# A change to a kernel

A Trainium2 kernel in raw Bass. Each change is traced through the code before it is run; then its result is given, and at the end why.

## The inputs

From the reference program:

~~~python
D_MODEL = 2048
BATCH = 1
SEQ = 256
DEPTH = 1
GRID_W = 64
CTX_LEN = 256
D_MIX = D_MODEL
HEAD_DIM = 128
D_ATTN = D_MIX // 2
N_Q_HEADS = D_ATTN // HEAD_DIM
N_KV_HEADS = 2
Q_PER_KV = N_Q_HEADS // N_KV_HEADS
D_KV = N_KV_HEADS * HEAD_DIM
WINDOW = 128
BLOCK = 128
D_GMLP = D_MIX // 4
N_GMLP_HEADS = D_GMLP // HEAD_DIM
GMLP_CHUNK = 128
D_CONV = D_MIX - D_ATTN - D_GMLP
CONV_WIDTH = 31
Q_END = D_ATTN
K_END = Q_END + D_KV
V_END = K_END + D_KV
G_END = V_END + 2 * D_GMLP
D_IN = G_END + 2 * D_CONV
N_EXPERTS = 16
N_EXPERT_GROUPS = 4
EXPERTS_PER_GROUP = N_EXPERTS // N_EXPERT_GROUPS
TOP_K = 2
D_EXPERT = 1024
ROPE_THETA = 10000.0
EPS = 1e-6
NEG_INF = -1e30
kernel_name = 'hybrid_parallel_heads_dit_block'
_drawn_inputs = setup_inputs
def setup_inputs(seed: int = 0) -> dict:
    key = jax.random.key(seed)
    ks = jax.random.split(key, 26)
    f32 = jnp.float32
    D = D_MODEL
    def nrm(k, shape, s):
        return jax.random.normal(k, shape, f32) * s
    return {
        'x': nrm(ks[0], (BATCH, SEQ, D), 1.0),
        'c': nrm(ks[1], (BATCH, D), 1.0),
        'ctx': nrm(ks[2], (BATCH, CTX_LEN, D), 1.0),
        'c_ctx': nrm(ks[3], (D,), 1.0),
        'w_mod': nrm(ks[4], (DEPTH, D, 6 * D), 0.5 * D ** -0.5),
        'b_mod': nrm(ks[5], (DEPTH, 6 * D), 0.02),
        'norm_mix_g': 1.0 + nrm(ks[6], (DEPTH, D), 0.02),
        'norm_ffn_g': 1.0 + nrm(ks[7], (DEPTH, D), 0.02),
        'w_in': nrm(ks[8], (DEPTH, D, D_IN), D ** -0.5),
        'w_out': nrm(ks[9], (DEPTH, D_MIX, D), D_MIX ** -0.5),
        'q_norm_g': 1.0 + nrm(ks[10], (DEPTH, HEAD_DIM), 0.02),
        'k_norm_g': 1.0 + nrm(ks[11], (DEPTH, HEAD_DIM), 0.02),
        'attn_sink': nrm(ks[12], (DEPTH, N_Q_HEADS), 0.5),
        'gmlp_ln_g': 1.0 + nrm(ks[13], (DEPTH, D_GMLP), 0.02),
        'gmlp_ln_b': nrm(ks[14], (DEPTH, D_GMLP), 0.02),
        'gmlp_w_s': nrm(ks[15], (DEPTH, N_GMLP_HEADS, GMLP_CHUNK, GMLP_CHUNK), GMLP_CHUNK ** -0.5),
        'gmlp_b_s': 1.0 + nrm(ks[16], (DEPTH, N_GMLP_HEADS, GMLP_CHUNK), 0.02),
        'conv_w': nrm(ks[17], (DEPTH, CONV_WIDTH, D_CONV), CONV_WIDTH ** -0.5),
        'conv_b': nrm(ks[18], (DEPTH, D_CONV), 0.02),
        'conv_ln_g': 1.0 + nrm(ks[19], (DEPTH, D_CONV), 0.02),
        'conv_ln_b': nrm(ks[20], (DEPTH, D_CONV), 0.02),
        'w_router': nrm(ks[21], (D, N_EXPERTS), D ** -0.5),
        'router_bias': nrm(ks[22], (N_EXPERTS,), 0.01),
        'w_gate': nrm(ks[23], (DEPTH, N_EXPERTS, D, D_EXPERT), D ** -0.5),
        'w_up': nrm(ks[24], (DEPTH, N_EXPERTS, D, D_EXPERT), D ** -0.5),
        'w_down': nrm(ks[25], (DEPTH, N_EXPERTS, D_EXPERT, D), D_EXPERT ** -0.5),
    }
def setup_inputs(seed=0):
    import zlib
    import numpy as np
    out = dict(_drawn_inputs(seed))
    spreads = {}
    factors = {'norm_mix_g': 5.218,
     'q_norm_g': 24.207,
     'k_norm_g': 25.789,
     'attn_sink': 8.0,
     'gmlp_ln_g': 33.024,
     'gmlp_ln_b': 34.322,
     'gmlp_b_s': 32.171,
     'conv_b': 64.0,
     'conv_ln_g': 200.0,
     'conv_ln_b': 64.0,
     'norm_ffn_g': 8.0,
     'router_bias': 7.804}
    for name, (base, spread) in spreads.items():
        noise = np.random.default_rng([zlib.crc32(name.encode()), seed]).standard_normal(out[name].shape)
        drawn = base * np.exp(spread * noise) if base else spread * noise
        out[name] = __import__('jax').numpy.asarray(drawn.astype(out[name].dtype))
    for name, factor in factors.items():
        out[name] = (out[name] * factor).astype(out[name].dtype)
    return out
~~~

## The kernel

This version passes the check below. Parts that the changes do not touch are left out, as marked.

~~~python
from contextlib import ExitStack
import numpy as np
import concourse.bass as bass
from concourse import mybir
F32 = mybir.dt.float32
I32 = mybir.dt.int32
ALU = mybir.AluOpType
ACT = mybir.ActivationFunctionType
AX = mybir.AxisListType
P = 128
D = 2048
KT = D // P
SEQ = 256
TT = SEQ // P
HD = 128
NH, NKV = 8, 2
GRID_W = 64
CW = 31
PAD = CW // 2
NE, NG, EPG = 16, 4, 4
FE = 1024
EPS = 1e-6
BIG = 1e30
N = 512
SLOTS = 8
CH = 2048
BASE, REST = 64, 32
BLK = BASE + REST
NBLK = -(-SEQ // BLK)
CAND = NBLK * NE
JOBS = NE + (2 * SEQ - NE) // BLK + 1
JCH = 24
GROUPS = [("a", 2560), ("g", 3072), ("kv", 1024), ("q0", 0), ("q1", 512), ("v", 2048), ("u", 1536)]
# ... lines 34 to 37 left out
    def some_mods(upto):
        nonlocal m
        while m < min(upto, len(mods)):
            seq.append(mods[m])
            m += 1
            if mods[m - 1][2] == KT - 1 and mods[m - 1][1] != 2:
                pending.append(("ext", mods[m - 1][1], 0))
    after = {
        (KV_, 3): [("convsum",)], (Q0_, 0): [("convsq",)],
        (Q0_, 1): [("kT",)], (Q1_, 0): [("qT", 0)], (V_, 1): [("qT", 1)],
        (U_, 3): [("spatial",)],
    }
# ... lines 50 to 84 left out
SCHEDULE = make_schedule()
CHUNK_STEPS = [("mod", p, k) for p in (0, 1) for k in range(KT)] + [
    s for s in SCHEDULE if s[0] in ("mod", "wout") or (s[0] == "win" and s[2] % 2 == 0)]
NPRE = len(CHUNK_STEPS)
NUMBER = {s: n for n, s in enumerate(CHUNK_STEPS)}
def constants():
# ... lines 91 to 95 left out
    col = np.tile(np.arange(GRID_W, dtype=f), rows)
# ... lines 97 to 103 left out
    one = np.ones((P, 1))
    t = {
        "ident": p == c,
        "before": p < c,
        "mask0": np.where(c <= p, 0, -BIG),
        "mask1": np.where(c >= p, 0, -BIG),
        "slots": one * np.arange(BLK)[None],
        "base2": one * (c % BASE),
        "rest4": one * (BASE + c % REST),
        "jobno": one * np.arange(JOBS)[None],
        "sel": (p == 32 * (np.arange(8) // 2)[None] + (np.arange(8) % 2)[None]),
        "spread": (p == 32 * (np.arange(N) // P)[None]),
# ... lines 116 to 128 left out
CONST_AT, ALL_COLS, _ = constants()
CONST_COLS = CONST_AT["cos"][0]
def build(nc, x, c, ctx, c_ctx, w_mod, b_mod, norm_mix_g, norm_ffn_g, w_in, w_out, q_norm_g, k_norm_g,
          attn_sink, gmlp_ln_g, gmlp_ln_b, gmlp_w_s, gmlp_b_s, conv_w, conv_b, conv_ln_g, conv_ln_b,
          w_router, router_bias, w_gate, w_up, w_down, consts, out):
    with ExitStack() as stack:
        def sb(name, shape, dt=F32):
            return stack.enter_context(nc.sbuf_tensor(name, shape, dt))
        def sem(name):
            return stack.enter_context(nc.semaphore(name))
# ... lines 139 to 141 left out
        nT_all = sb("nT_all", [P, KT * 2 * SEQ])
# ... lines 143 to 162 left out
        rs_tok = sb("rs_tok", [P, 2 * TT])
        rope = sb("rope", [P, 4, TT, HD])
        work = sb("work", [P, 1024])
        heads = sb("heads", [P, 1024])
        yT = sb("yT", [P, 4, SEQ + 2 * PAD])
        bufA = sb("bufA", [P, 1024])
        bufB = sb("bufB", [P, 1024])
# ... lines 170 to 175 left out
        rrow = sb("rrow", [1, NE])
        def k_(name):
            at, n = CONST_AT[name]
            if at >= CONST_COLS:
                return heads[:, at - CONST_COLS:at - CONST_COLS + n]
            return const[:, at:at + n]
        ident, ones = k_("ident"), k_("ones")
# ... lines 183 to 186 left out
        tail = TT * D
        def part(buf, at, n):
            return buf[:, at:at + n]
        xg = part(nT_all, tail, KT * BLK).rearrange("p (k s) -> p k s", k=KT)
        osb = [part(nT_all, tail + 1536, 1024), part(nT_all, tail + 2560, 512)]
        sT = [part(nT_all, tail + 3072 + 256 * i, 256).rearrange("p (t n) -> p t n", t=TT) for i in range(2)]
        hT = [part(nT_all, tail + 3584, 512), part(bufA, 0, 256)]
        silu_g = [part(work, 0, 512), part(bufA, 256, 256)]
        hidden = [part(work, 512, 512), part(bufA, 512, 256)]
        oh_in = part(bufB, 0, TT * BLK).rearrange("p (t s) -> p t s", t=TT)
        oh_out = [part(bufB, 256 + 256 * i, 256).rearrange("p (t s) -> p t s", t=TT) for i in range(2)]
        w_s = work[:, 0:N].rearrange("p (h q) -> p h q", h=4)
        conv_rows = work[0:CW + 1, N:2 * N]
        bc = probs[:].rearrange("p t n -> p (t n)")[:, 0:3 * SEQ].rearrange("p (i t) -> p i t", i=3)
# ... lines 201 to 205 left out
        job = yT_flat[:, 768:768 + 4 * JOBS].rearrange("p (i t j) -> p i t j", i=2, t=TT)
# ... lines 207 to 216 left out
        ps = stack.enter_context(nc.psum_tensor("ps", [P, 8, N], F32))
        Z = [ps[:, i, :] for i in range(4)]
        S = [ps[:, 4, :], ps[:, 5, :]]
        T, M = ps[:, 6, :], ps[:, 7, :]
        Gb, Ub, Db = [ps[:, 0, :], ps[:, 1, 0:256]], [ps[:, 2, :], ps[:, 3, 0:256]], [ps[:, 4:6, :], ps[:, 6, :]]
        Xb, Yb = ps[:, 0:4, :], ps[:, 4:8, :]
        pair = {A_: 0, G_: 2, KV_: 0, Q0_: 2, Q1_: 0, V_: 2, U_: 0}
        rows_in, const_in, tok_in, bias_in, misc_in = (sem(s) for s in (
            "rows_in", "const_in", "tok_in", "bias_in", "misc_in"))
        landed = [sem(f"landed{i}") for i in range(SLOTS)]
        slot_free = sem("slot_free")
# ... lines 228 to 255 left out
        oh_ready, gathered, xg_ready, silu_saved, hidden_ready = (sem(s) for s in (
            "oh_ready", "gathered", "xg_ready", "silu_saved", "hidden_ready"))
        ehT_done, ehT_saved, o_act, o_dve, scattered, summed = (sem(s) for s in (
            "ehT_done", "ehT_saved", "o_act", "o_dve", "scattered", "summed"))
        out_ready, out_sent = sem("out_ready"), sem("out_sent")
        dve_step = sem("dve_step")
        block = stack.enter_context(nc.Block())
        def slot(n):
            return ring[:, n % SLOTS, :]
        def used_chunk(n):
            return SLOTS + n + 1
        def used(g):
            return used_chunk(NUMBER["win", g, 6])
        def used_out(g):
            return used_chunk(NUMBER["wout", g, 3])
        dve_count = [0]
        def link(ins):
            dve_count[0] += 1
            ins.then_inc(dve_step, 1)
            nc.vector.wait_ge(dve_step, dve_count[0])
        @block.sync
        def _(sp):
            for n, (kind, a, b) in enumerate(CHUNK_STEPS):
                sp.wait_ge(slot_free, n + 1)
                if kind == "mod":
                    dst, src = slot(n), w_mod[b * P:(b + 1) * P, a * D:(a + 1) * D]
                else:
                    w, col = (w_in, GROUPS[a][1]) if kind == "win" else (w_out, a * N)
                    q = b // 2 if kind == "win" else b
                    dst = slot(n).rearrange("p (k n) -> p k n", k=4)
                    src = w[q * 4 * P:(q + 1) * 4 * P, col:col + N].rearrange("(k p) n -> p k n", p=P)
                sp.dma_start(dst, src).then_inc(landed[n % SLOTS], 16)
            sp.wait_ge(table_ready, 1)
            jobs = sp.value_load(n_i[0:1, 2 * JOBS:2 * JOBS + 1], min_val=1, max_val=JOBS - 1)
            with sp.Fori(0, jobs) as j:
                e = sp.value_load(n_i[0:1, bass.ds(j, 1)], min_val=0, max_val=NE - 1)
                for i in range(JCH):
                    n = NPRE + i
                    sp.wait_ge(slot_free, j * JCH + (n + 1))
                    if i < 16:
                        w = (w_gate if i < 8 else w_up)[bass.ds(e, 1)].rearrange("e k f -> (e k) f")
                        src = w[(i % 8) * 2 * P:(i % 8 + 1) * 2 * P, :].rearrange("(k p) f -> p k f", p=P)
                        dst = slot(n).rearrange("p (k f) -> p k f", k=2)
                    else:
                        w = w_down[bass.ds(e, 1)].rearrange("e k f -> (e k) f")
                        src, dst = w[(i - 16) * P:(i - 15) * P, :], slot(n)
                    sp.dma_start(dst, src).then_inc(landed[n % SLOTS], 16)
            for q in range(4):
                sp.wait_ge(out_ready, q + 1)
                t, h = q // 2, q % 2
                sp.dma_start(out[t * P:(t + 1) * P, h * 1024:(h + 1) * 1024],
                             tokens[:, t, h * 1024:(h + 1) * 1024]).then_inc(out_sent, 16)
            sp.wait_ge(out_sent, 64)
        @block.gpsimd
        def _(pool):
            pool.memset(silu_c[:], 0.0).then_inc(zeroed, 1)
            pool.memset(mod_bias[:], 0.0).then_inc(zeroed, 1)
            pool.memset(yT[:], 0.0).then_inc(zeroed, 1)
            pool.memset(small[:, 63:64], 0.0).then_inc(slot_free, SLOTS)
            pool.memset(small[:, 62:63], 0.0).then_inc(modcol_saved, 1)
            pool.memset(small[:, 61:62], 0.0).then_inc(summed, 4)
            pool.wait_ge(scale_done, 1)
            for k in range(KT):
                pool.tensor_scalar(nT[:, k, SEQ:2 * SEQ], nT[:, k, SEQ:2 * SEQ], scale_mix[:, k, 1:2],
                                   modcol[:, 0, k, 1:2], ALU.mult, ALU.add).then_inc(nC_ready, 1)
            pool.wait_ge(slot_free, used(U_))
            pool.memset(nT_all[:, 0:TT * D], 0.0).then_inc(y_zeroed, 1)
        @block.tensor
        def _(pe):
            pe.wait_ge(const_in, 16)
            pe.wait_ge(rows_in, 16 * 7)
            pe.transpose(S[0][:, 0:76], rows[:], ident[0:76, 0:76]).then_inc(rowsT_done, 1)
            pe.wait_ge(misc_in, 16 * 11)
            for q in range(4):
# ... lines 330 to 342 left out
            def mod_products(n, k):
                for i in range(4):
                    mm = pe.matmul(M[32 * i:32 * i + 32, :], silu_c[:, k, :], slot(n)[:, i * N:(i + 1) * N],
                                   start=(k == 0), stop=(k == KT - 1))
                mm.then_inc(slot_free, 1)
            def add_bias(bias):
                pe.matmul(M, ident, bias, start=False, stop=True, skip_group_check=True).then_inc(mod_done, 1)
            def to_columns():
                for q in range(4):
                    mm = pe.matmul(M[:, 8 * q:8 * q + 8], modrow[:, q * P:(q + 1) * P], k_("sel"),
                                   start=True, stop=True)
                mm.then_inc(ext_done, 1)
# ... lines 355 to 366 left out
            for step in SCHEDULE:
# ... lines 368 to 521 left out
                elif kind == "wout":
# ... lines 523 to 536 left out
                    for i in range(4):
                        k = 4 * c4 + i
                        w = slot(n).rearrange("p (k n) -> p k n", k=4)[:, i, :]
                        for t in range(TT):
                            mm = pe.matmul(Z[b + t], mixT[:, k, t * P:(t + 1) * P], w,
                                           start=(k == 0), stop=(k == KT - 1))
                    mm.then_inc(slot_free, 1)
                elif kind == "hT":
                    g = step[1]
# ... lines 546 to 556 left out
                elif kind == "route":
# ... lines 558 to 593 left out
                    else:
# ... lines 595 to 602 left out
                        pe.matmul(S[1][0:1, 256 + JOBS:256 + 2 * JOBS], vcol[:, 2:3], onehot_j[:],
                                  start=True, stop=True).then_inc(table_done, 1)
            for i in range(4):
                pe.wait_ge(mod_saved, 6) if i == 0 else pe.wait_ge(bcast_saved, 4 + i)
                pe.matmul(M, k_("spread")[:, i * P:(i + 1) * P], modrow[:], start=True, stop=True) \
                    .then_inc(bcast_done, 1)
            pe.wait_ge(bcast_saved, 8)
            def gather():
                for k in range(KT):
                    for t in range(TT):
                        mm = pe.matmul(Xb[:, k // 4, (k % 4) * BLK:(k % 4 + 1) * BLK],
                                       tokens[:, t, k * P:(k + 1) * P], oh_in[:, t, :],
                                       start=(t == 0), stop=(t == TT - 1))
                mm.then_inc(gathered, 1)
            def experts(j, wide):
                def arrived(i):
                    n = NPRE + i
                    pe.wait_ge(landed[n % SLOTS], j * (16 * JCH // SLOTS) + 16 * (n // SLOTS + 1))
                    return slot(n)
                pe.wait_ge(xg_ready, j + 1)
                pe.wait_ge(summed, j * 4 + 4)
                for m, out_b in ((0, Gb), (1, Ub)):
                    for i in range(8):
                        w = arrived(8 * m + i).rearrange("p (k f) -> p k f", k=2)
# ... lines 627 to 631 left out
                        for kk in range(2 * wide):
                            k = 2 * i + kk
                            for f in range(4):
                                mm = pe.matmul(out_b[1][REST * f:REST * (f + 1), :], xg[:, k, BASE:BLK],
                                               w[:, kk, f * 256:(f + 1) * 256], start=(k == 0), stop=(k == KT - 1))
                        mm.then_inc(slot_free, 1)
                pe.wait_ge(hidden_ready, j + 1)
                for i in range(1 + wide):
                    for q in range(4 // (i + 1)):
                        pe.transpose(Gb[i][:, q * P:(q + 1) * P], hidden[i][:, q * P:(q + 1) * P], ident)
                    for t in range(TT):
                        mm = pe.transpose(Ub[i][:, t * P:(t + 1) * P], oh_out[i][:, t, :], ident)
                mm.then_inc(ehT_done, 1)
                pe.wait_ge(ehT_saved, j + 1)
                for i in range(8):
                    w = arrived(16 + i)
                    for q in (0, 2, 1, 3):
                        mm = pe.matmul(Db[0][BASE * (q // 2):BASE * (q // 2 + 1), q % 2, :],
                                       hT[0][:, (i % 4) * P + BASE * (i // 4):(i % 4) * P + BASE * (i // 4 + 1)],
                                       w[:, q * N:(q + 1) * N], start=(i == 0), stop=(i == 7))
                    for q in range(4 * wide):
                        mm = pe.matmul(Db[1][REST * q:REST * (q + 1), :],
                                       hT[1][:, (i % 2) * P + REST * (i // 2):(i % 2) * P + REST * (i // 2 + 1)],
                                       w[:, q * N:(q + 1) * N], start=(i == 0), stop=(i == 7))
                    mm.then_inc(slot_free, 1)
                pe.wait_ge(oh_ready, j + 2)
                gather()
                pe.wait_ge(o_act, j + 1)
                pe.wait_ge(o_dve, j + 1)
                for t in range(TT):
                    for q in (0, 2, 1, 3):
                        if t == 1 and q in (0, 2):
                            pe.wait_ge(summed, j * 4 + (5 + q // 2))
                        mm = pe.matmul(Yb[:, q, :], sT[0][BASE * (q // 2):BASE * (q // 2 + 1), t, :],
                                       osb[0][BASE * (q // 2):BASE * (q // 2 + 1), (q % 2) * N:(q % 2 + 1) * N],
                                       start=True, stop=not wide)
                    for q in range(4 * wide):
                        mm = pe.matmul(Yb[:, q, :], sT[1][REST * q:REST * (q + 1), t, :],
                                       osb[1][REST * q:REST * (q + 1), :], start=False, stop=True)
                    mm.then_inc(scattered, 1)
            pe.wait_ge(table_ready, 1)
            jobs = pe.value_load(n_i[0:1, 2 * JOBS:2 * JOBS + 1], min_val=1, max_val=JOBS - 1)
            pe.wait_ge(oh_ready, 1)
            gather()
            with pe.Fori(0, jobs) as j:
                wide = pe.value_load(n_i[0:1, bass.ds(j + JOBS, 1)], min_val=0, max_val=1)
                with pe.If(wide):
# ... lines 679 to 682 left out
        def _(act):
# ... lines 684 to 709 left out
            act.wait_ge(setupT_done, 1)
            copy(w_sT[:].rearrange("p h q -> p (h q)"), T).then_inc(wsT_saved, 1)
            act.wait_ge(tok_in, 16 * 4)
            for t in range(2 * TT):
# ... lines 714 to 720 left out
            def save_mod(idx):
                act.wait_ge(mod_done, idx + 1)
                copy(modrow[:], M).then_inc(mod_saved, 1)
            def save_columns(idx, p):
                act.wait_ge(ext_done, idx + 1)
                copy(modcol[:, p, :, :].rearrange("p (i q) r -> p q i r", i=4),
                     M[:, 0:32].rearrange("p (q i r) -> p q i r", q=4, i=4)).then_inc(modcol_saved, 1)
            for idx in range(2):
                save_mod(idx)
                save_columns(idx, idx)
            act.wait_ge(slot_free, used(A_))
            copy(bufA[:], ps[:, 0:2, :]).then_inc(a_saved, 1)
            act.wait_ge(slot_free, used(G_))
            act.activation(bufB[:], ps[:, 2:4, :], ACT.Sigmoid).then_inc(g_saved, 1)
            save_mod(2)
            save_columns(2, 3)
            def squares(idx, bank):
                if idx:
                    act.wait_ge(rope_done, idx)
                act.activation(work[:].rearrange("p (t n) -> p t n", t=TT), ps[:, bank:bank + 2, :], ACT.Square) \
                    .then_inc(sq_saved, 1)
            act.wait_ge(slot_free, used(KV_))
            w4 = work[:].rearrange("p (t n) -> p t n", t=2 * TT)
            act.activation(w4[:, 0:2], ps[:, 0:2, 0:SEQ], ACT.Square)
            act.activation(w4[:, 2:4], ps[:, 4:6, 0:SEQ], ACT.Square).then_inc(sq_saved, 1)
            copy(vtok[:, 0:2], ps[:, 0:2, SEQ:N]).then_inc(v_saved, 1)
            copy(vtok[:, 2:4], ps[:, 4:6, SEQ:N]).then_inc(v_saved, 1)
# ... lines 748 to 763 left out
            def exps(h):
                act.wait_ge(neg_max, h + 1)
                if h:
                    act.wait_ge(pT_done, 2 * h)
                for t in range(TT):
                    act.activation(probs[:, t, :], S[t], ACT.Exp, bias=small[:, 2 + t:3 + t], scale=HD ** -0.5,
                                   accum_out=small[:, 4 + t:5 + t]).then_inc(exp_done, 1)
                for t in range(TT):
                    act.activation(small[:, 6 + t:7 + t], sink[:, h:h + 1], ACT.Exp, bias=small[:, 2 + t:3 + t]) \
                        .then_inc(exp_done, 1)
            def save_pT(h):
                if h:
                    act.wait_ge(pv_done, h)
                for t in range(TT):
                    act.wait_ge(pT_done, 2 * h + t + 1)
                    copy(probsT[:, :, t * P:(t + 1) * P], (S[0] if t else T).rearrange("p (k t) -> p k t", k=4)) \
                        .then_inc(pT1_saved if t else pT0_saved, 1)
            def save_pv(h):
                act.wait_ge(pv_done, h + 1)
                copy(mixT[:, h, :], S[1][:, 0:SEQ]).then_inc(pv_saved, 1)
            for h in range(NH):
                if h == 2:
                    act.wait_ge(slot_free, used(Q1_))
                    squares(2, 0)
                exps(h)
# ... lines 789 to 797 left out
                save_pv(h)
            act.wait_ge(slot_free, used(V_))
            act.wait_ge(csq_done, 1)
            act.activation(bufA[:], ps[:, 2:4, :], ACT.Gelu_apprx_tanh).then_inc(gelu_v, 1)
            save_mod(4)
            act.wait_ge(slot_free, used(U_))
            act.activation(bufB[:], ps[:, 0:2, :], ACT.Gelu_apprx_tanh).then_inc(gelu_u, 1)
            for i in range(4):
                act.wait_ge(bcast_done, i + 1)
                copy(gate_b[:, i * N:(i + 1) * N], M).then_inc(bcast_saved, 1)
            act.wait_ge(gatedT_done, 1)
            for t in range(TT):
# ... lines 810 to 825 left out
            for i in range(4):
                act.wait_ge(bcast_done, 5 + i)
                copy(gate_b[:, i * N:(i + 1) * N], M).then_inc(bcast_saved, 1)
            act.wait_ge(table_ready, 1)
            jobs = act.value_load(n_i[0:1, 2 * JOBS:2 * JOBS + 1], min_val=1, max_val=JOBS - 1)
            def save_tokens():
                for k in range(KT):
                    last = act.activation(xg[:, k, :], Xb[:, k // 4, (k % 4) * BLK:(k % 4 + 1) * BLK], ACT.Identity,
                                          bias=modcol[:, 3, k, 0:1], scale=scale_ffn[:, k:k + 1])
                last.then_inc(xg_ready, 1)
            def job_evac(j, wide):
                act.wait_ge(slot_free, j * JCH + used_chunk(NPRE + 7))
                for i in range(1 + wide):
                    last = act.activation(silu_g[i], Gb[i], ACT.Silu)
                last.then_inc(silu_saved, 1)
                act.wait_ge(ehT_done, j + 1)
                for i in range(1 + wide):
                    copy(hT[i], Gb[i])
                    last = copy(sT[i].rearrange("p t n -> p (t n)"), Ub[i][:, 0:SEQ])
                last.then_inc(ehT_saved, 1)
                act.wait_ge(slot_free, j * JCH + used_chunk(NPRE + 23))
                last = copy(osb[0][:, 0:N], Db[0][:, 0, :])
                if wide:
                    last = copy(osb[1], Db[1])
                last.then_inc(o_act, 1)
            act.wait_ge(gathered, 1)
            save_tokens()
            with act.Fori(0, jobs) as j:
                wide = act.value_load(n_i[0:1, bass.ds(j + JOBS, 1)], min_val=0, max_val=1)
                with act.If(wide):
                    job_evac(j, True)
                with act.Else():
                    job_evac(j, False)
                act.wait_ge(gathered, j + 2)
                save_tokens()
        @block.vector
        def _(dve):
            tt, ts, stt = nc.vector.tensor_tensor, nc.vector.tensor_scalar, nc.vector.scalar_tensor_tensor
            def rsqrt(y, v, tmp):
                link(ts(y.bitcast(I32), v.bitcast(I32), 1, None, ALU.logical_shift_right))
                link(ts(y.bitcast(I32), y.bitcast(I32), -1.0, float(0x5F3759DF), ALU.mult, ALU.add))
                for _ in range(3):
                    link(tt(tmp, y, y, ALU.mult))
                    link(tt(tmp, tmp, v, ALU.mult))
                    link(ts(tmp, tmp, -0.5, 1.5, ALU.mult, ALU.add))
                    link(tt(y, y, tmp, ALU.mult))
            def bcast(ap, shape):
                return ap.broadcast_to(shape)
            dve.wait_ge(silu_done, 1)
            nc.vector.tensor_copy(cols[:], S[0][:, 32:76]).then_inc(cols_saved, 1)
            dve.wait_ge(setupT_done, 1)
            nc.vector.tensor_copy(conv_cols[:], S[1][:, 0:P].rearrange("p (q n) -> p q n", q=4)) \
# ... lines 878 to 889 left out
            for t in range(2 * TT):
                if t >= 2:
                    dve.wait_ge(tokT_done, 4 * (t - 1))
                ts(early[:, t % 2, :], tokens[:, t, :], rs_tok[:, t:t + 1], None, ALU.mult).then_inc(scaled, 1)
                if t:
                    for q in (0, 2):
# ... lines 896 to 915 left out
            for tap in range(CW):
                for q in range(4):
                    if tap:
                        dve.wait_ge(dve_step, dve_count[0] - 3)
                        ins = stt(acc[:, q, :], yT[:, q, tap:tap + SEQ], conv_cols[:, q, tap:tap + 1],
                                  acc[:, q, :], ALU.mult, ALU.add)
                    else:
                        ins = ts(acc[:, q, :], yT[:, q, 0:SEQ], conv_cols[:, q, 0:1],
                                 conv_cols[:, q, CW:CW + 1], ALU.mult, ALU.add)
                    ins.then_inc(dve_step, 1)
                    dve_count[0] += 1
            dve.wait_ge(dve_step, dve_count[0])
            ts(small[:, 32:33], small[:, 63:64], 1.0, None, ALU.mult).then_inc(conv_done, 1)
            dve.wait_ge(csum_done, 1)
            link(ts(bc[:, 0, :], T[:, 0:SEQ], 1.0 / N, None, ALU.mult))
            tt(acc, acc, bc[:, 0:1, :].broadcast_to([P, 4, SEQ]), ALU.subtract).then_inc(centred, 1)
            dve.wait_ge(centred, 1)
            def head_norm(idx):
                dve.wait_ge(sq_saved, idx + 1)
                link(nc.vector.tensor_reduce(ss[:], work[:].rearrange("p (h d) -> p h d", h=8), AX.X, ALU.add))
                link(ts(ss[:], ss[:], 1.0 / HD, EPS, ALU.mult, ALU.add))
                rsqrt(stat[:], ss[:], small[:, 8:16])
            def rotate(z, at, n_heads, table, t):
                shape = [P, n_heads, 64]
                zh = z.rearrange("p (h d) -> p h d", d=HD)
                o = heads[:, at:at + n_heads * HD].rearrange("p (h d) -> p h d", d=HD)
                w = work[:, at:at + n_heads * HD].rearrange("p (h d) -> p h d", d=HD)
                last = tt(o, zh, rope[:, table, t:t + 1, :].broadcast_to([P, n_heads, HD]), ALU.mult)
                for a, b in ((0, 64), (64, 0)):
                    last = tt(w[:, :, a:a + 64], zh[:, :, b:b + 64],
                              rope[:, table + 1, t:t + 1, a:a + 64].broadcast_to(shape), ALU.mult)
                return last
            def finish_heads(n):
                link(tt(heads[:, 0:n], heads[:, 0:n], work[:, 0:n], ALU.add))
                tt(heads[:].rearrange("p (h d) -> p h d", d=HD), heads[:].rearrange("p (h d) -> p h d", d=HD),
                   stat[:].unsqueeze(2).broadcast_to([P, 8, HD]), ALU.mult).then_inc(rope_done, 1)
# ... lines 952 to 966 left out
            def q_heads(idx, bank):
                head_norm(idx)
                dve.wait_ge(headT_done, idx)
                for t in range(TT):
                    last = rotate(ps[:, bank + t, :], t * N, 4, 0, t)
                    if t == 0:
                        link(last)
                last.then_inc(qk_read, 1)
                dve.wait_ge(qk_read, idx + 1)
                finish_heads(1024)
# ... lines 977 to 1039 left out
            def g8(i):
                return rt[:, i].rearrange("p t e -> p (t e)")[:, 0:16].rearrange("p (g a) -> p g a", a=2)
            def g1(i):
                return rt[:, i].rearrange("p t e -> p (t e)")[:, 0:8]
# ... lines 1044 to 1051 left out
            def first_max(values, numbers, n, mx, eq, low, hot):
                shape = [P, TT, n]
                link(nc.vector.tensor_reduce(mx, values, AX.X, ALU.max))
                link(tt(eq, values, mx.unsqueeze(2).broadcast_to(shape), ALU.is_equal))
                link(tt(eq, eq, numbers.unsqueeze(1).broadcast_to(shape), ALU.mult))
                link(nc.vector.tensor_reduce(low, eq, AX.X, ALU.min))
                link(tt(hot, numbers.unsqueeze(1).broadcast_to(shape), low.unsqueeze(2).broadcast_to(shape),
                        ALU.is_equal))
# ... lines 1060 to 1086 left out
            link(ts(vcol[:, 2:3], T[0:CAND, 128:129], k_("blk_lo")[0:CAND, :], float(BASE),
                    ALU.subtract, ALU.is_gt))
            ts(vcol[:, 0:1], T[0:CAND, 128:129], k_("blk_lo")[0:CAND, :], None, ALU.is_gt).then_inc(count_saved, 1)
            link(tt(pos, pos, mask, ALU.mult))
            link(ts(pos, pos, -1.0, None, ALU.add))
# ... lines 1092 to 1104 left out
            dve.wait_ge(candT_done, 1)
            nc.vector.tensor_copy(candT.rearrange("c t i p -> c (t i p)"), S[0][0:CAND, :]).then_inc(table_oh, 1)
            dve.wait_ge(table_done, 1)
            link(nc.vector.tensor_copy(job.rearrange("p i t j -> p (i t j)"), S[1][:, 0:4 * JOBS]))
            nc.vector.tensor_copy(n_i[:, 0:2 * JOBS], S[1][0:1, 256:256 + 2 * JOBS]).then_inc(table_ready, 1)
            dve.wait_ge(table_ready, 1)
            def one_hots(j):
                for t in range(TT):
                    ts(oh_in[:, t, :], k_("slots"), job[:, 0, t, bass.ds(j, 1)], rs_tok[:, t:t + 1],
                       ALU.is_equal, ALU.mult)
                for i, table in enumerate(("base2", "rest4")):
                    for t in range(TT):
                        last = ts(oh_out[i][:, t, :], k_(table), job[:, 0, t, bass.ds(j, 1)],
                                  job[:, 1, t, bass.ds(j, 1)], ALU.is_equal, ALU.mult)
                last.then_inc(oh_ready, 1)
            def hidden_product(j, wide):
                dve.wait_ge(silu_saved, j + 1)
                dve.wait_ge(slot_free, j * JCH + used_chunk(NPRE + 15))
                for i in range(1 + wide):
                    last = tt(hidden[i], silu_g[i], Ub[i], ALU.mult)
                last.then_inc(hidden_ready, 1)
            jobs = dve.value_load(n_i[0:1, 2 * JOBS:2 * JOBS + 1], min_val=1, max_val=JOBS - 1)
            one_hots(0)
            dve.wait_ge(y_zeroed, 1)
            with dve.Fori(0, jobs) as j:
                wide = dve.value_load(n_i[0:1, bass.ds(j + JOBS, 1)], min_val=0, max_val=1)
                with dve.If(wide):
                    hidden_product(j, True)
                with dve.Else():
                    hidden_product(j, False)
                dve.wait_ge(ehT_done, j + 1)
                one_hots(j + 1)
                dve.wait_ge(slot_free, j * JCH + used_chunk(NPRE + 23))
                nc.vector.tensor_copy(osb[0][:, N:2 * N], Db[0][:, 1, :]).then_inc(o_dve, 1)
                for t in range(TT):
                    dve.wait_ge(scattered, j * 2 + (t + 1))
                    for h in range(2):
                        y = yacc[:, t, h, :]
                        tt(y, Yb[:, 2 * h:2 * h + 2, :].rearrange("p a n -> p (a n)"), y, ALU.add) \
                            .then_inc(summed, 1)
            dve.wait_ge(summed, jobs * 4 + 4)
            dve.wait_ge(bcast_saved, 8)
            for q in range(4):
# ... lines 1148 to 1152 left out
INPUTS = ["x", "c", "ctx", "c_ctx", "w_mod", "b_mod", "norm_mix_g", "norm_ffn_g", "w_in", "w_out",
          "q_norm_g", "k_norm_g", "attn_sink", "gmlp_ln_g", "gmlp_ln_b", "gmlp_w_s", "gmlp_b_s", "conv_w",
          "conv_b", "conv_ln_g", "conv_ln_b", "w_router", "router_bias", "w_gate", "w_up", "w_down"]
SHAPES = {"x": (SEQ, D), "ctx": (SEQ, D), "c": (16, P), "c_ctx": (16, P), "norm_mix_g": (16, P),
# ... lines 1157 to 1162 left out
def kernel(**inputs):
# ... lines 1164 to 1167 left out
    for name in INPUTS:
        a = np.ascontiguousarray(inputs[name]).reshape(SHAPES[name])
        arrays[name + "_dram"] = a
        args.append(nc.dram_tensor(name + "_dram", a.shape, F32, kind="ExternalInput").ap())
    _, _, tables = constants()
    table = np.concatenate([np.broadcast_to(v, (P, v.shape[1])) for v in tables.values()], 1).astype(np.float32)
    arrays["tables_dram"] = np.ascontiguousarray(table)
    args.append(nc.dram_tensor("tables_dram", table.shape, F32, kind="ExternalInput").ap())
    out = nc.dram_tensor("out_dram", (SEQ, D), F32, kind="ExternalOutput").ap()
# ... lines 1177 to 1180 left out
~~~

## The check

Each version is built for the chip and then run in the instruction-level simulator with its race detector on. The run must end, and the outputs must be finite and agree with the reference within bounds. A version can fail by a data race, a semaphore race, a deadlock, NaN or inf, wrong values, a read of memory that it has not written, or a refusal by the build. The simulator fills memory that was never written with NaN and refuses most reads of bytes that still belong to an earlier tile.

## Change 1, to the kernel above

~~~diff
--- before.py
+++ after.py
@@ -108,8 +108,6 @@
         "mask0": np.where(c <= p, 0, -BIG),
         "mask1": np.where(c >= p, 0, -BIG),
         "slots": one * np.arange(BLK)[None],
-        "base2": one * (c % BASE),
-        "rest4": one * (BASE + c % REST),
         "jobno": one * np.arange(JOBS)[None],
         "sel": (p == 32 * (np.arange(8) // 2)[None] + (np.arange(8) % 2)[None]),
         "spread": (p == 32 * (np.arange(N) // P)[None]),
@@ -188,13 +186,13 @@
         def part(buf, at, n):
             return buf[:, at:at + n]
         xg = part(nT_all, tail, KT * BLK).rearrange("p (k s) -> p k s", k=KT)
-        osb = [part(nT_all, tail + 1536, 1024), part(nT_all, tail + 2560, 512)]
-        sT = [part(nT_all, tail + 3072 + 256 * i, 256).rearrange("p (t n) -> p t n", t=TT) for i in range(2)]
-        hT = [part(nT_all, tail + 3584, 512), part(bufA, 0, 256)]
-        silu_g = [part(work, 0, 512), part(bufA, 256, 256)]
-        hidden = [part(work, 512, 512), part(bufA, 512, 256)]
+        outs = part(nT_all, tail + 1536, D)
+        spread_T = part(nT_all, tail + 3584, 256).rearrange("p (t n) -> p t n", t=TT)
+        hT = [part(bufA, 0, 512), part(nT_all, tail + 3840, 256)]
+        silu_g = [part(work, 0, 512), part(bufA, 512, 256)]
+        hidden = [part(work, 512, 512), part(bufA, 768, 256)]
         oh_in = part(bufB, 0, TT * BLK).rearrange("p (t s) -> p t s", t=TT)
-        oh_out = [part(bufB, 256 + 256 * i, 256).rearrange("p (t s) -> p t s", t=TT) for i in range(2)]
+        oh_out = part(bufB, 256, TT * BLK).rearrange("p (t s) -> p t s", t=TT)
         w_s = work[:, 0:N].rearrange("p (h q) -> p h q", h=4)
         conv_rows = work[0:CW + 1, N:2 * N]
         bc = probs[:].rearrange("p t n -> p (t n)")[:, 0:3 * SEQ].rearrange("p (i t) -> p i t", i=3)
@@ -218,8 +216,8 @@
         Z = [ps[:, i, :] for i in range(4)]
         S = [ps[:, 4, :], ps[:, 5, :]]
         T, M = ps[:, 6, :], ps[:, 7, :]
-        Gb, Ub, Db = [ps[:, 0, :], ps[:, 1, 0:256]], [ps[:, 2, :], ps[:, 3, 0:256]], [ps[:, 4:6, :], ps[:, 6, :]]
-        Xb, Yb = ps[:, 0:4, :], ps[:, 4:8, :]
+        Gb, Ub, Db = [ps[:, 0, :], ps[:, 1, 0:256]], [ps[:, 2, :], ps[:, 3, 0:256]], [ps[:, 0:2, :], ps[:, 2, :]]
+        Xb = Yb = ps[:, 4:8, :]
         pair = {A_: 0, G_: 2, KV_: 0, Q0_: 2, Q1_: 0, V_: 2, U_: 0}
         rows_in, const_in, tok_in, bias_in, misc_in = (sem(s) for s in (
             "rows_in", "const_in", "tok_in", "bias_in", "misc_in"))
@@ -258,7 +256,13 @@
         ehT_done, ehT_saved, o_act, o_dve, scattered, summed = (sem(s) for s in (
             "ehT_done", "ehT_saved", "o_act", "o_dve", "scattered", "summed"))
         out_ready, out_sent = sem("out_ready"), sem("out_sent")
-        dve_step = sem("dve_step")
+        dve_step, spread_saved = sem("dve_step"), sem("spread_saved")
+        def save_outputs(eng, copy, odd, wide):
+            for q in (odd, 2 + odd):
+                if wide:
+                    copy(outs[BASE:BLK, q * N:(q + 1) * N], Db[1][REST * q:REST * (q + 1), :])
+                copy(outs[0:BASE, q * N:(q + 1) * N], Db[0][BASE * (q // 2):BASE * (q // 2 + 1), odd, :]) \
+                    .then_inc(o_dve if odd else o_act, 1)
         block = stack.enter_context(nc.Block())
         def slot(n):
             return ring[:, n % SLOTS, :]
@@ -607,8 +611,8 @@
                 pe.matmul(M, k_("spread")[:, i * P:(i + 1) * P], modrow[:], start=True, stop=True) \
                     .then_inc(bcast_done, 1)
             pe.wait_ge(bcast_saved, 8)
-            def gather():
-                for k in range(KT):
+            def gather(half):
+                for k in range(8 * half, 8 * half + 8):
                     for t in range(TT):
                         mm = pe.matmul(Xb[:, k // 4, (k % 4) * BLK:(k % 4 + 1) * BLK],
                                        tokens[:, t, k * P:(k + 1) * P], oh_in[:, t, :],
@@ -620,7 +624,6 @@
                     pe.wait_ge(landed[n % SLOTS], j * (16 * JCH // SLOTS) + 16 * (n // SLOTS + 1))
                     return slot(n)
                 pe.wait_ge(xg_ready, j + 1)
-                pe.wait_ge(summed, j * 4 + 4)
                 for m, out_b in ((0, Gb), (1, Ub)):
                     for i in range(8):
                         w = arrived(8 * m + i).rearrange("p (k f) -> p k f", k=2)
@@ -635,14 +638,19 @@
                                 mm = pe.matmul(out_b[1][REST * f:REST * (f + 1), :], xg[:, k, BASE:BLK],
                                                w[:, kk, f * 256:(f + 1) * 256], start=(k == 0), stop=(k == KT - 1))
                         mm.then_inc(slot_free, 1)
+                pe.wait_ge(oh_ready, j + 2)
+                pe.wait_ge(summed, j * 4 + 4)
+                gather(0)
                 pe.wait_ge(hidden_ready, j + 1)
                 for i in range(1 + wide):
                     for q in range(4 // (i + 1)):
                         pe.transpose(Gb[i][:, q * P:(q + 1) * P], hidden[i][:, q * P:(q + 1) * P], ident)
-                    for t in range(TT):
-                        mm = pe.transpose(Ub[i][:, t * P:(t + 1) * P], oh_out[i][:, t, :], ident)
+                for t in range(TT):
+                    mm = pe.transpose(Ub[0][0:BLK, t * P:(t + 1) * P], oh_out[:, t, :], ident)
                 mm.then_inc(ehT_done, 1)
+                gather(1)
                 pe.wait_ge(ehT_saved, j + 1)
+                pe.wait_ge(spread_saved, j + 1)
                 for i in range(8):
                     w = arrived(16 + i)
                     for q in (0, 2, 1, 3):
@@ -654,25 +662,23 @@
                                        hT[1][:, (i % 2) * P + REST * (i // 2):(i % 2) * P + REST * (i // 2 + 1)],
                                        w[:, q * N:(q + 1) * N], start=(i == 0), stop=(i == 7))
                     mm.then_inc(slot_free, 1)
-                pe.wait_ge(oh_ready, j + 2)
-                gather()
-                pe.wait_ge(o_act, j + 1)
-                pe.wait_ge(o_dve, j + 1)
-                for t in range(TT):
-                    for q in (0, 2, 1, 3):
-                        if t == 1 and q in (0, 2):
+                pe.wait_ge(xg_ready, j + 2)
+                rows_used = BLK if wide else BASE
+                for t in range(TT):
+                    for q in range(4):
+                        if t == 0:
+                            pe.wait_ge(o_dve if q % 2 else o_act, j * 2 + (q // 2 + 1))
+                        elif q % 2 == 0:
                             pe.wait_ge(summed, j * 4 + (5 + q // 2))
-                        mm = pe.matmul(Yb[:, q, :], sT[0][BASE * (q // 2):BASE * (q // 2 + 1), t, :],
-                                       osb[0][BASE * (q // 2):BASE * (q // 2 + 1), (q % 2) * N:(q % 2 + 1) * N],
-                                       start=True, stop=not wide)
-                    for q in range(4 * wide):
-                        mm = pe.matmul(Yb[:, q, :], sT[1][REST * q:REST * (q + 1), t, :],
-                                       osb[1][REST * q:REST * (q + 1), :], start=False, stop=True)
-                    mm.then_inc(scattered, 1)
+                        mm = pe.matmul(Yb[:, q, :], spread_T[0:rows_used, t, :],
+                                       outs[0:rows_used, q * N:(q + 1) * N], start=True, stop=True)
+                        if q % 2:
+                            mm.then_inc(scattered, 1)
             pe.wait_ge(table_ready, 1)
             jobs = pe.value_load(n_i[0:1, 2 * JOBS:2 * JOBS + 1], min_val=1, max_val=JOBS - 1)
             pe.wait_ge(oh_ready, 1)
-            gather()
+            gather(0)
+            gather(1)
             with pe.Fori(0, jobs) as j:
                 wide = pe.value_load(n_i[0:1, bass.ds(j + JOBS, 1)], min_val=0, max_val=1)
                 with pe.If(wide):
@@ -828,11 +834,11 @@
                 copy(gate_b[:, i * N:(i + 1) * N], M).then_inc(bcast_saved, 1)
             act.wait_ge(table_ready, 1)
             jobs = act.value_load(n_i[0:1, 2 * JOBS:2 * JOBS + 1], min_val=1, max_val=JOBS - 1)
-            def save_tokens():
-                for k in range(KT):
+            def save_tokens(half):
+                for k in range(8 * half, 8 * half + 8):
                     last = act.activation(xg[:, k, :], Xb[:, k // 4, (k % 4) * BLK:(k % 4 + 1) * BLK], ACT.Identity,
                                           bias=modcol[:, 3, k, 0:1], scale=scale_ffn[:, k:k + 1])
-                last.then_inc(xg_ready, 1)
+                return last
             def job_evac(j, wide):
                 act.wait_ge(slot_free, j * JCH + used_chunk(NPRE + 7))
                 for i in range(1 + wide):
@@ -840,24 +846,23 @@
                 last.then_inc(silu_saved, 1)
                 act.wait_ge(ehT_done, j + 1)
                 for i in range(1 + wide):
-                    copy(hT[i], Gb[i])
-                    last = copy(sT[i].rearrange("p t n -> p (t n)"), Ub[i][:, 0:SEQ])
+                    last = copy(hT[i], Gb[i])
                 last.then_inc(ehT_saved, 1)
+                act.wait_ge(gathered, j * 2 + 3)
+                save_tokens(0)
+                act.wait_ge(gathered, j * 2 + 4)
+                save_tokens(1).then_inc(xg_ready, 1)
                 act.wait_ge(slot_free, j * JCH + used_chunk(NPRE + 23))
-                last = copy(osb[0][:, 0:N], Db[0][:, 0, :])
-                if wide:
-                    last = copy(osb[1], Db[1])
-                last.then_inc(o_act, 1)
-            act.wait_ge(gathered, 1)
-            save_tokens()
+                save_outputs(act, copy, 0, wide)
+            act.wait_ge(gathered, 2)
+            save_tokens(0)
+            save_tokens(1).then_inc(xg_ready, 1)
             with act.Fori(0, jobs) as j:
                 wide = act.value_load(n_i[0:1, bass.ds(j + JOBS, 1)], min_val=0, max_val=1)
                 with act.If(wide):
                     job_evac(j, True)
                 with act.Else():
                     job_evac(j, False)
-                act.wait_ge(gathered, j + 2)
-                save_tokens()
         @block.vector
         def _(dve):
             tt, ts, stt = nc.vector.tensor_tensor, nc.vector.tensor_scalar, nc.vector.scalar_tensor_tensor
@@ -1108,37 +1113,42 @@
             link(nc.vector.tensor_copy(job.rearrange("p i t j -> p (i t j)"), S[1][:, 0:4 * JOBS]))
             nc.vector.tensor_copy(n_i[:, 0:2 * JOBS], S[1][0:1, 256:256 + 2 * JOBS]).then_inc(table_ready, 1)
             dve.wait_ge(table_ready, 1)
-            def one_hots(j):
-                for t in range(TT):
-                    ts(oh_in[:, t, :], k_("slots"), job[:, 0, t, bass.ds(j, 1)], rs_tok[:, t:t + 1],
-                       ALU.is_equal, ALU.mult)
-                for i, table in enumerate(("base2", "rest4")):
-                    for t in range(TT):
-                        last = ts(oh_out[i][:, t, :], k_(table), job[:, 0, t, bass.ds(j, 1)],
-                                  job[:, 1, t, bass.ds(j, 1)], ALU.is_equal, ALU.mult)
+            def gather_matrix(j):
+                for t in range(TT):
+                    last = ts(oh_in[:, t, :], k_("slots"), job[:, 0, t, bass.ds(j, 1)], rs_tok[:, t:t + 1],
+                              ALU.is_equal, ALU.mult)
                 last.then_inc(oh_ready, 1)
+            def spread_matrix(j):
+                for t in range(TT):
+                    last = ts(oh_out[:, t, :], k_("slots"), job[:, 0, t, bass.ds(j, 1)],
+                              job[:, 1, t, bass.ds(j, 1)], ALU.is_equal, ALU.mult)
+                return last
             def hidden_product(j, wide):
                 dve.wait_ge(silu_saved, j + 1)
                 dve.wait_ge(slot_free, j * JCH + used_chunk(NPRE + 15))
                 for i in range(1 + wide):
                     last = tt(hidden[i], silu_g[i], Ub[i], ALU.mult)
                 last.then_inc(hidden_ready, 1)
+                dve.wait_ge(ehT_done, j + 1)
+                nc.vector.tensor_copy(spread_T[0:BLK].rearrange("p t n -> p (t n)"), Ub[0][0:BLK, 0:SEQ]) \
+                    .then_inc(spread_saved, 1)
+                dve.wait_ge(slot_free, j * JCH + used_chunk(NPRE + 23))
+                save_outputs(dve, nc.vector.tensor_copy, 1, wide)
             jobs = dve.value_load(n_i[0:1, 2 * JOBS:2 * JOBS + 1], min_val=1, max_val=JOBS - 1)
-            one_hots(0)
+            gather_matrix(0)
             dve.wait_ge(y_zeroed, 1)
             with dve.Fori(0, jobs) as j:
                 wide = dve.value_load(n_i[0:1, bass.ds(j + JOBS, 1)], min_val=0, max_val=1)
+                dve.wait_ge(gathered, j * 2 + 2)
+                gather_matrix(j + 1)
+                spread_matrix(j)
                 with dve.If(wide):
                     hidden_product(j, True)
                 with dve.Else():
                     hidden_product(j, False)
-                dve.wait_ge(ehT_done, j + 1)
-                one_hots(j + 1)
-                dve.wait_ge(slot_free, j * JCH + used_chunk(NPRE + 23))
-                nc.vector.tensor_copy(osb[0][:, N:2 * N], Db[0][:, 1, :]).then_inc(o_dve, 1)
-                for t in range(TT):
-                    dve.wait_ge(scattered, j * 2 + (t + 1))
+                for t in range(TT):
                     for h in range(2):
+                        dve.wait_ge(scattered, j * 4 + (2 * t + h + 1))
                         y = yacc[:, t, h, :]
                         tt(y, Yb[:, 2 * h:2 * h + 2, :].rearrange("p a n -> p (a n)"), y, ALU.add) \
                             .then_inc(summed, 1)
~~~

### Trace

1. The hunks in order.
   - Constants: "base2" and "rest4" go.
   - Views: `outs`, `spread_T` and `hT[1]` lie in the `nT_all` tail. `hT[0]`, `silu_g[1]` and `hidden[1]` lie in `bufA`. `oh_out` is 192 columns of `bufB`.
   - PSUM: `Db` moves to banks 0-2; `Xb` and `Yb` share banks 4-7.
   - `spread_saved` and `save_outputs` are new, the latter using `o_act` and `o_dve`.
   - Tensor: `gather(half)` is split, moved before and after the transposes; the scatter uses up to 96 rows at once.
   - Scalar: `save_tokens(half)` moves inside `job_evac`.
   - Vector: `one_hots` becomes `gather_matrix` and `spread_matrix`; the sums wait on a finer `scattered` count.

2. Space. The tail starts at column TT*D = 4096 of 8192. `xg` takes 16*96 = 1536, `outs` 1536-3584, `spread_T` 3584-3840, `hT[1]` 3840-4096, an exact fit. In `bufA`, 0-512, 512-768 and 768-1024 are disjoint. In `bufB`, `oh_in` is 0-192 and `oh_out` 256-448. Constant offsets come from `CONST_AT`; no printed use of the removed names survives. `constants` is partly left out.

3. Is the new spread the same matrix? The old tables matched slots 0-63 and 64-95; `k_("slots")` matches 0-95. Transposing `oh_out[:, t, :]`, [128, 96], gives [96, 128] in `Ub[0][0:BLK, ...]`, bank 2. With `outs[0:rows_used, q*N:...]` the contraction is over slots and yields tokens by 512 columns. A narrow job uses rows 0-63, all written. Equivalent.

4. Does `save_outputs` place each product correctly? Down matmuls put column block q in `Db[0]` rows 64*(q//2), bank q%2, and for a wide job in `Db[1]` rows 32*q. The helper with `odd` takes q = odd and 2+odd, reading bank `odd` and rows 32*q into `outs` rows 64-95. Starts are 0, 32, 64 and 96, with 32 rows wherever the start is 32 or 96. Scalar and Vector may read PSUM and write SBUF. Each increment sits on the second copy, behind the wide one on a strict FIFO queue, the same form as the kernel's other last-of-group increments.

5. Do Scalar and Vector collide there? `Db[0]` puts Scalar in bank 0 and Vector in bank 1. In bank 2 Scalar reads quadrants 0 and 2, Vector 1 and 3. The Trainium skill's PSUM page says different quadrants of one bank measured clean, so the rule holds although the bank is shared. A simulator checking whole banks would object; nothing printed shows that.

6. `gathered` and `oh_ready`. Before the loop, `gather_matrix(0)` gives `oh_ready` 1 and two gathers give `gathered` 2. Trip 0: Vector waits 2, writes table 1, `oh_ready` 2; Tensor waits 2, then raises `gathered` to 3 and 4. Scalar waits 3 and 4. Trip 5: Vector waits 12, `oh_ready` 7; Scalar waits 13 and 14. The last trip reads column `jobs`, at most JOBS-1. Counts agree, and `oh_in` is overwritten only after its gathers.

7. `spread_matrix(j)` carries no increment. Is its write ordered before the transpose? It precedes `hidden_product`, whose last instruction raises `hidden_ready`, which Tensor awaits; the Vector queue is FIFO. Overwriting waits for the previous `ehT_done`, passed in the prior trip. Closed.

8. Banks 4-7, shared by X and Y. First gathers: Tensor has waited for `table_ready` (Vector's last S and T reads) and `bcast_saved` 8 (Scalar's reads of M and, by its queue order, earlier ones). Trip j: `pe.wait_ge(summed, j * 4 + 4)` precedes `gather(0)`; 4 is preloaded, and each trip adds 4, so all Y reads are over. The preceding `xg_ready` wait covers X reads. While Scalar reads banks 4-5, `gather(1)` writes 6-7. The scatter waits `xg_ready, j + 2`, after both saves. Closed.

9. `xg` itself: it is rewritten after `gathered` 2j+3, behind all gate and up matmuls of job j. The PSUM page says matmuls complete in program order. Closed.

10. Banks 0-2. The transposes overwrite banks 0 and 2 after `hidden_ready`, which follows Silu through `silu_saved` and the product's read. Down matmuls wait for `ehT_saved` (banks 0-1) and `spread_saved` (bank 2). The next job's gate matmuls follow scatter waits `o_act` and `o_dve` up to 2j+2: trip 0 waits 1, 1, 2, 2; trip 5 waits 11, 11, 12, 12. All reads of `Db` are therefore over. Bank 3 is released by `hidden_ready`.

11. Scatter counts. `scattered` rises after q=1 and q=3 of each t: four per trip. Vector waits 4j+1 to 4j+4. Tensor's t=1 waits `summed` 4j+5 at q=0 and 4j+6 at q=2, the two t=0 sums. While banks 4-5 are summed, 6-7 are written. The final `jobs*4+4` matches.

12. Can the moved work form a cycle? Trip 0: the first `gather(0)` needs `oh_ready` 2, which Vector gives before waiting for Silu. Scalar waits `ehT_done`; Tensor raises it after `hidden_ready`, then gathers without waiting. Scalar copies `hT`, saves tokens, then waits for the down chunks; Vector copies `spread_T`. Tensor needs those two copies for down, then `xg_ready` and the outputs. Every wait is raised by earlier work; no cycle. Slot counts are unchanged.

13. SBUF reuse. `silu_g` rewrites follow the earlier product through `hidden_ready` and the next chunk count; `hidden` and `hT` rewrites follow `ehT_done`. `outs` and `spread_T` are rewritten behind Tensor's previous scatter, through next-trip slot and transpose counts. The first use of `bufA` 768-1024 and of `hT[0]` comes after the table; the old version already wrote 0-768 there. Earlier aliases are partly left out; the printed `gelu_v` use of `bufA` finishes before the mixer output that routing needs.

14. Accumulation flags: each gather pair finishes before the next start in its bank, and the scatter is now single matmuls with start and stop. The base part of `experts` is partly left out, but its targets are unchanged. No narrow job reads unwritten rows.

15. Forecast: no fault found. The riskiest new access is the gather into the banks that also hold Y; `pe.wait_ge(summed, j * 4 + 4)` and `pe.wait_ge(xg_ready, j + 2)` close it. The residual doubt is bank 2 shared by quadrant in `save_outputs`, and unseen aliases of `bufA`. A pass is expected.

Verdict before the run: it passes the check (chance of passing: 87 in 100).

### Result

The version passed the check.

## Why change 1 passed

A near version failed with a data race:

~~~text
PsumBankConflict: PSUM bank conflict (core 0): PE WRITE(ps) and the earlier DVE READ(ps) both use PSUM bank 2, partitions 0-31, and nothing orders them: the earlier instruction is DVE instruction #445 and engine PE is only synchronized with DVE instructions through #444.
Prior Instruction I-3991 : DVE TensorCopy wait:S[ehT_done]>=R[DVE_tmp_3980] out=[dt.float32@nT_all_set+7680:[[8192, 96], [1, 256]]] in=[dt.float32@ps_set+1024:[[4096, 96], [1, 256]]]  update:S[spread_saved]++1
[cut]
~~~

From that version to this one:

~~~diff
--- before.py
+++ after.py
@@ -651,4 +651,5 @@
                 gather(1)
                 pe.wait_ge(ehT_saved, j + 1)
+                pe.wait_ge(spread_saved, j + 1)
                 for i in range(8):
                     w = arrived(16 + i)
@@ -663,5 +664,4 @@
                     mm.then_inc(slot_free, 1)
                 pe.wait_ge(xg_ready, j + 2)
-                pe.wait_ge(spread_saved, j + 1)
                 rows_used = BLK if wide else BASE
                 for t in range(TT):
~~~

The easiest place to break is bank 2, to which this change adds a down product in a wide job. The transposed spread matrix sits there (`Ub[0][0:BLK, ...]`) until Vector copies it to `spread_T`. A wide job's down products for slots 64-95 then go to `Db[1] = ps[:, 2, :]`.

`ehT_saved` covers only Scalar's `hT` copies. The line that keeps Vector's read ahead of the write is `pe.wait_ge(spread_saved, j + 1)`, standing before the down loop.

The near version has that wait only after `pe.wait_ge(xg_ready, j + 2)`. There it protects the scatter's read of `spread_T`, but comes after the down matmuls. Its message names I-3991, the copy that updates `spread_saved`, reading `ps_set+1024`, which is 2 × 512, bank 2, on 96 partitions. The PE write is not named; on partitions 0-31 it is likely the wide job's `Db[1]` matmul at q=0. Engine PE knew DVE only through #444, one short of #445.

The deciding rule is on the Trainium skill's PSUM page and in the message: two engines on one bank and quadrant must be ordered. On a chip the near version risks `PSUM_COLLISION` or a spoiled spread matrix (not run).

The trace in hindsight. The forecast was right. Step 10 decided it: it pairs `spread_saved` with bank 2 before the down matmuls, the wait whose position the near version changes. Step 15 ranked the X/Y banks as riskiest; the near version broke at bank 2 instead.

Step 10 is false in one count: "The transposes overwrite banks 0 and 2" omits bank 1, which `Gb[1]` gives in a wide job. `hidden_ready`, behind `silu_saved`, still covers it.

Step 7 is false in one clause: the last instruction of `hidden_product` is now a copy in `save_outputs`, and `hidden_ready` rises on its last multiply. That multiply still follows `spread_matrix(j)` on the Vector queue, so the conclusion stands.

The other counts recompute correctly, including tail columns 4096 to 8192.

The pass settles step 5's doubt for the simulator: the quadrant split of bank 2 in `save_outputs` was accepted. Steps 2, 13 and 14 rested partly on left-out lines.

To carry over. When a change lets one PSUM bank hold first a matrix that Vector copies out and then a later matmul's output, check that Tensor is ordered after that copy (here by `spread_saved`) before the overwriting matmul, not merely before the copied data is used.
